# A change to a kernel

A Trainium2 kernel in raw Bass. Each change is traced through the code before it is run; then its result is given, and at the end why.

## The inputs

From the reference program:

~~~python
D_MODEL = 1024
BATCH = 1
SEQ = 2048
DEPTH = 1
MLA_HEADS = 4
QK_NOPE_DIM = 128
QK_ROPE_DIM = 64
QK_DIM = QK_NOPE_DIM + QK_ROPE_DIM
V_HEAD_DIM = 128
Q_LORA_RANK = 512
KV_LORA_RANK = 256
MLA_WIDTH = MLA_HEADS * V_HEAD_DIM
ROPE_THETA = 10000.0
Q_BLOCK = 128
POOL_WINDOWS = (2, 4, 8, 16)
POOL_GROUPS = len(POOL_WINDOWS)
POOL_WIDTH = D_MODEL - MLA_WIDTH
POOL_GROUP_DIM = POOL_WIDTH // POOL_GROUPS
MIX_WIDTH = MLA_WIDTH + POOL_WIDTH
IN_SPLITS = (Q_LORA_RANK, KV_LORA_RANK, QK_ROPE_DIM, MLA_WIDTH, POOL_WIDTH, POOL_WIDTH)
IN_WIDTH = sum(IN_SPLITS)
RMS_EPS = 1e-6
LN_EPS = 1e-5
N_META = 16
MIX_WIDTH_2 = D_MODEL
ATTN_WIDTH = MIX_WIDTH_2 // 2
HGRN_WIDTH = MIX_WIDTH_2 - ATTN_WIDTH
ATTN_HEADS = 8
ATTN_HEAD_DIM = ATTN_WIDTH // ATTN_HEADS
KV_RANK = 128
IDX_HEADS = 4
IDX_DIM = 64
TOPK_MAX = 256
HGRN_EXPAND = 128
HGRN_HEADS = HGRN_WIDTH // HGRN_EXPAND
HGRN_CHUNK = 64
REL_BUCKETS = 32
REL_MAX_DIST = 128
DN_ALPHA = (2 * DEPTH) ** 0.25
EPS = 1e-6
def setup_inputs(seed=0):
    out = dict(first_inputs(seed))
    for name, value in second_inputs(seed + 1).items():
        if name != "x":
            out[name + "_2"] = value
    return out
def setup_inputs(seed=0):
    import zlib
    import numpy as np
    out = dict(_drawn_inputs(seed))
    spreads = {}
    factors = {'q_norm_g': 8.0,
     'w_uq': 3.011,
     'kv_norm_g': 8.0,
     'pool_scale': 3.042,
     'ln_b': 2.718,
     'meta_tokens_2': 7.056,
     'rel_bias_2': 8.0,
     'kv_norm_g_2': 8.0,
     'hgrn_norm_g_2': 2.89,
     'ln_b_2': 2.676}
    for name, (base, spread) in spreads.items():
        noise = np.random.default_rng([zlib.crc32(name.encode()), seed]).standard_normal(out[name].shape)
        drawn = base * np.exp(spread * noise) if base else spread * noise
        out[name] = __import__('jax').numpy.asarray(drawn.astype(out[name].dtype))
    for name, factor in factors.items():
        out[name] = (out[name] * factor).astype(out[name].dtype)
    return out
~~~

## The kernel

This version passes the check below. Parts that the changes do not touch are left out, as marked.

~~~python
import concourse.bass as bass
import numpy as np
from concourse import mybir
from contextlib import ExitStack
D = 1024
S = 2048
P = 128
KC = D // P
TB = 512
G = S // TB
NB = S // P
BG = TB // P
# ... lines 13 to 15 left out
QK_DIM = 192
# ... lines 17 to 24 left out
H3 = 4
LEVELS = (64, 32, 16, 8, 4, 2, 1)
NEAR = 2 * P
ROUNDS = 24
# ... lines 29 to 40 left out
NVEC = _at
# ... lines 42 to 69 left out
    for st in mla_steps(g):
# ... lines 71 to 105 left out
def index_rows(g, blocks):
# ... lines 107 to 144 stand in the diff
    last = plain.index(("decayed", g, 1))
    total = sum(weight_of_step(st) for st in plain[first + 1:last])
    passed, r = 0.0, 0
    for n, st in enumerate(plain):
        yield st
        if n == first:
            yield ("range", g, st[2])
# ... lines 152 to 158 stand in the diff
                due -= 1
        if st[0] == "index_row" and st[3] == len(index_chunks(BG * g + st[2])) - 1 and n < first:
            yield ("range", g, st[2])
        if n == last:
            yield ("ranked", g)
    assert r == 2 * ROUNDS
def tiles_of(step):
    kind, g = step[0], step[1]
    if kind == "level":
# ... lines 168 to 175 stand in the diff
        return [("h_t", *step[1:], e) for e in range(2)]
    if kind == "index_row":
        return [("index", BG * g + step[2], step[3], h) for h in range(HI)]
    if kind in ("2square", "2scale", "2store", "begun", "range", "bracket", "round", "ranked", "h_inverse"):
# ... lines 180 to 185 left out
def far_chunks(i):
    n = keys_of(i) - near_width(i)
    return [(c, min(TB, n - c)) for c in range(0, n, TB)]
# ... lines 189 to 191 left out
def needs_topk(i):
    return keys_of(i) > TOPK
# ... lines 194 to 203 left out
PAIRS = H2 // 2
# ... lines 205 to 207 left out
def attention_steps(g):
# ... lines 209 to 219 stand in the diff
        yield from [("turn", u, e, c) for e in range(2) for c in range(min(2, count))]
        if p == PAIRS - 1:
            yield ("meta_turn", i)
        for c in range(max(1, count - 1)):
            if c > 0:
                yield from [("turn", u, e, c + 1) for e in range(2)]
            last = c == max(1, count - 1) - 1
# ... lines 227 to 240 left out
def tiles_of_attention(g):
    units = pair_units(g)
    for st in attention_steps(g):
# ... lines 244 to 251 left out
        elif st[0] == "meta_turn":
# ... lines 253 to 258 stand in the diff
    users = [v for v in range(u) if slot_no(g, v) == slot_no(g, u)]
# ... lines 260 to 276 left out
        for step in second_steps(g):
# ... lines 278 to 285 left out
    kind = name[0]
# ... lines 287 to 290 left out
    if kind in ("xq", "gate_a", "u", "gate_b"):
        return ("w_in_q", 4 * ("xq", "gate_a", "u", "gate_b").index(kind) + name[2])
    if kind in ("q_nope", "q_rope"):
# ... lines 294 to 298 left out
    if kind in SECOND_CHUNKS:
# ... lines 300 to 318 left out
def program(nc, A, out_t):
# ... lines 320 to 328 left out
    with ctx:
        def sem(name):
            return ctx.enter_context(nc.semaphore(name))
        def alloc(stack, name, shape, dt=f32):
            return stack.enter_context(nc.sbuf_tensor(name, shape, dt))
        ring = [alloc(ctx, f"weights{i}", [P, KC * P]) for i in range(SLOTS)]
        ident = alloc(ctx, "ident", [P, P])
        ones = alloc(ctx, "ones", [P, P])
        vec = alloc(ctx, "vec", [P, NVEC])
        eps = alloc(ctx, "eps", [P, 2])
        even_odd = [alloc(ctx, f"group_{n}", [P, KC, TB]) for n in ("even", "odd")]
        y_all = alloc(ctx, "y_all", [P, KC, TB])
        probs = alloc(ctx, "probs", [P, 2 * S])
        prob_t = alloc(ctx, "prob_t", [P, PT_SLOTS, TB])
        gate = alloc(ctx, "gate", [P, 4, TB])
        std = alloc(ctx, "std", [P, TB])
        rstd = alloc(ctx, "rstd", [P, TB])
        tmp = alloc(ctx, "tmp", [P, 2, TB])
        o_sb = alloc(ctx, "o_sb", [P, TB])
# ... lines 348 to 372 left out
        two = ExitStack()
        kh = alloc(two, "kh", [P, G, PAIRS, TB])
        v2 = alloc(two, "v2", [P, NB, TB])
        qa = alloc(two, "qa", [P, 4, TB])
        pt_last = alloc(two, "pt_last", [P, TB])
        wi = alloc(two, "wi", [P, BG, HI])
        bias = alloc(two, "bias", [P, H2, NEAR])
        state = alloc(two, "state", [P, H3, P])
# ... lines 381 to 396 left out
        m2 = alloc(two, "m2", [P, 2, H2])
        sums2 = alloc(two, "sums2", [P, 2, H2])
        lb = alloc(two, "lb", [P, 2, H3])
# ... lines 400 to 405 stand in the diff
        spread_1 = prob_t[:, 0, :].rearrange("p (n q) -> p n q", q=QUAD)
# ... lines 407 to 409 left out
        hf, hk, hb, hqb = (probs[:, n * 1024:(n + 1) * 1024].rearrange("p (e t) -> p e t", e=2) for n in range(4))
        ki = gate[:, :, :].rearrange("p j t -> p (j t)")
        qi = prob_t[:, 0:2, :]
        INDEX_END = 2 * S - 5 * P
        c_g = index[:, INDEX_END:INDEX_END + TB]
# ... lines 415 to 434 left out
        kd_t = prob_t[:, 0:2, :]
        def x_of(g):
            return even_odd[g % 2]
        def y_of(g):
# ... lines 439 to 444 stand in the diff
            return x_of(g)[:, 0:4, :].rearrange("p k t -> p (k t)").rearrange("p (h n) -> p h n", h=H2)
# ... lines 446 to 463 left out
        tile_ready = sem("tile_ready")
# ... lines 465 to 470 left out
        dve_step = sem("dve_step")
# ... lines 472 to 494 left out
        std_read = sem("std_read")
        c_normed = sem("c_normed")
        lb_arg = sem("lb_arg")
        lb_exp = sem("lb_exp")
        f_made = sem("f_made")
        f_log = sem("f_log")
# ... lines 501 to 503 left out
        lev_made = sem("lev_made")
# ... lines 505 to 510 stand in the diff
        counted = sem("counted")
# ... lines 512 to 526 left out
        gates_made = sem("gates_made")
# ... lines 528 to 537 left out
            def step(eng, ins):
                count[0] += 1
                ins.then_inc(semaphore, 1)
                eng.wait_ge(semaphore, count[0])
# ... lines 542 to 544 left out
        def wait_tile(eng, *name):
            eng.wait_ge(tile_ready, T[name] + 1)
        def wait_drained(eng, *name):
            n = T[name]
            eng.wait_ge(drained[n % RING], n // RING + 1)
        def bank(*name):
            return banks[T[name] % RING]
        def drains(ins, *name):
            ins.then_inc(drained[T[name] % RING], 1)
# ... lines 554 to 572 left out
        def normalise(tag, g, dve, step, V):
# ... lines 574 to 578 left out
            else:
                V.reciprocal(rstd[:], std[:]).then_inc(std_read, 1)
                dve.wait_ge(std_read, N_STD[g] + 1)
            V.tensor_tensor(x_t[:], x_t[:], rstd[:].unsqueeze(1).broadcast_to([P, KC, TB]), ALU.mult).then_inc(scaled, 1)
# ... lines 583 to 589 left out
        def wait_y_free(eng, g):
            if g > 0:
                wait_tile(eng, "2var", g - 1)
            else:
# ... lines 594 to 608 stand in the diff
        def _(sp):
            first_constants = ((vec[:], A["vec"]), (pos_qi, A["pos_q"]), (pos_k4_i, A["pos_k4"]), (pos_i, A["pos_k"].broadcast_to([P, S])),
                               (w_ukv, A["w_ukv"]), (ident[:], A["ident"]), (pool_w[:], A["pool_w"]), (pool_cnt[:], A["pool_cnt"]))
# ... lines 612 to 670 left out
        def _(pool):
# ... lines 672 to 702 left out
            for g in range(G):
# ... lines 704 to 708 left out
                for j in range(4):
# ... lines 710 to 712 left out
                    for s in range(j + 1):
# ... lines 714 to 716 left out
                        dst = u_sum[:, s % 2, :]
# ... lines 718 to 729 left out
            for g in range(G):
# ... lines 731 to 735 left out
                for pair in range(2):
                    pool.wait_ge(f_summed, 2 * g + pair + 1)
                    for k, w in enumerate(LEVELS):
# ... lines 739 to 742 left out
                        mid = b[:, :, w - 1:w].broadcast_to([P, 2 * TB // (2 * w), w])
                        pool.tensor_tensor(e[:, :, 0:w], mid, b[:, :, 0:w], ALU.subtract).then_inc(lev_diff, 1)
                        pool.tensor_tensor(e[:, :, w:2 * w], b[:, :, w:2 * w], mid, ALU.subtract).then_inc(lev_diff, 1)
# ... lines 746 to 752 stand in the diff
                    wn = near_width(i)
# ... lines 754 to 761 left out
        def _(act):
# ... lines 763 to 875 left out
            def relus(i, c):
                wide_ = index_chunks(i)[c][1]
                for h in range(HI):
# ... lines 879 to 882 left out
                    drains(A_(tmp[:, m % 2, 0:wide_], bank("index", i, c, h)[:, 0:wide_], ACT.Relu,
                              scale=DH2 ** -0.5), "index", i, c, h)
# ... lines 885 to 896 left out
            def decays(g, pair):
                he = he_of(g)
                act.wait_ge(lev_made, level_no(g, pair, len(LEVELS) - 1))
                step(act, A_(decay[:], hb.rearrange("p e (b t) -> p e b t", b=BG)[:, :, :, P - 1], ACT.Exp))
                A_(he[1], hb, ACT.Exp).then_inc(lev_exp, 1)
                act.wait_ge(lev_diff, 15 * (2 * g + pair + 1))
                A_(he[0], he[0], ACT.Exp).then_inc(lev_exp, 1)
            def act_level(g, pair, lev):
                he = he_of(g)
# ... lines 906 to 911 stand in the diff
                    kind = st[0]
# ... lines 913 to 923 stand in the diff
                        gain_and_store("2", st[1], out_t, stored2)
                    elif kind == "round":
                        signs_of(g, st[2], st[3])
                    elif kind == "hq":
                        h = st[2]
                        wait_tile(act, *st)
                        if h == 2:
# ... lines 931 to 937 stand in the diff
                    elif kind == "2var":
                        act.wait_ge(std_read, N_STD[g - 1])
                        root(st, D, 1)
                    elif kind == "gate_h":
                        wait_y_free(act, g)
                        wait_tile(act, *st)
                        drains(A_(y_of(g)[:, 4 + st[2], :], bank(*st)[:], ACT.Copy), *st)
                    elif kind == "gate2":
# ... lines 946 to 948 left out
                        drains(A_(gate[:, st[2], :], bank(*st)[:], ACT.Copy), *st)
                    elif kind == "i":
                        wait_tile(act, *st)
                        drains(A_(h_i[:, st[2], :], bank(*st)[:], ACT.Copy), *st)
                    elif kind == "index_row":
                        relus(BG * g + st[2], st[3])
                    elif kind == "c":
                        wait_tile(act, *st)
                        step(act, A_(o_sb[:], bank(*st)[:], ACT.Square))
# ... lines 958 to 970 stand in the diff
                        drains(A_(kh[:, g, st[2], :], bank(*st)[:], ACT.Copy), *st)
                    elif kind == "level":
# ... lines 973 to 975 left out
                    elif kind == "decayed":
                        pair = st[2]
                        for b in range(BG):
# ... lines 979 to 1003 stand in the diff
                units = pair_units(g)
                for st in attention_steps(g):
                    kind = st[0]
                    if kind == "turn":
# ... lines 1008 to 1012 left out
                        if m >= 2:
# ... lines 1014 to 1019 stand in the diff
# ... lines 1020 to 1028 left out
                    elif kind == "meta_turn":
# ... lines 1030 to 1033 left out
                        drains(A_(pm_t[:], bank("pm_t", i)[:, 0:P], ACT.Copy), "pm_t", i)
# ... lines 1035 to 1041 left out
            for c in range(KC):
                act.wait_ge(tail_scaled, c + 1)
                A_(x_t[:, c, :], x_t[:, c, :], ACT.Identity, scale=vec[:, gain + c:gain + c + 1],
                   bias=vec[:, shift + c:shift + c + 1]).then_inc(x_out, 1)
        @block.vector
        def _(dve):
# ... lines 1048 to 1162 left out
                            wait_tile(dve, "score", i, h, r)
                            drains(V.tensor_tensor_reduce(out=probs_1[n % 2][:, r * TB:(r + 1) * TB], in0=bank("score", i, h, r)[:],
                                                          in1=mask[:, i % 2, r * TB:(r + 1) * TB], scale=1.0, scalar=-HUGE,
                                                          op0=ALU.add, op1=ALU.max, accum_out=stat[:, r:r + 1]), "score", i, h, r)
# ... lines 1167 to 1243 left out
            dve.wait_ge(f_log, 1)
# ... lines 1245 to 1248 left out
            V.tensor_tensor(me3, mb3[:, :, META - 1:META].broadcast_to([P, H3, META]), mb3, ALU.subtract).then_inc(lev_diff_meta, 1)
# ... lines 1250 to 1253 left out
            drains(V.tensor_copy(state[:], bank("m_u")[:].rearrange("p (h v) -> p h v", h=H3)), "m_u")
# ... lines 1255 to 1257 left out
            for j in range(4):
# ... lines 1259 to 1270 stand in the diff
                    for b in range(BG):
                        src = hf[:, e, b * P:(b + 1) * P]
                        ins = V.tensor_tensor_scan(hb[:, e, b * P:(b + 1) * P], src, src, 0.0, ALU.add, ALU.bypass)
# ... lines 1274 to 1278 left out
            def invert_heads(g, pair):
# ... lines 1280 to 1293 stand in the diff
                dst = index_of(i)[:, at:at + wide_]
# ... lines 1295 to 1299 left out
                for h in range(HI):
# ... lines 1301 to 1304 left out
                    if h == 0:
                        V.tensor_scalar(dst, src, w, None, ALU.mult).then_inc(index_added, 1)
# ... lines 1307 to 1385 left out
            def beside(i, p):
# ... lines 1387 to 1391 left out
            def decayed(g, pair, lev):
# ... lines 1393 to 1397 left out
            for g in range(G):
                he, ha, near = he_of(g), ha_of(g), near_of(g)
                for st in second_steps(g):
# ... lines 1401 to 1403 left out
                    elif kind == "2scale":
                        normalise("2", st[1], dve, step, V)
# ... lines 1406 to 1411 stand in the diff
                        if pair == 0 and g > 0:
                            wait_y_free(dve, g)
                            step(dve, V.memset(ha, 0.0))
                        for e in range(2):
                            wait_drained(dve, "hq", g, 2 * pair + e)
# ... lines 1417 to 1425 stand in the diff
                            step(dve, V.tensor_copy(ki[e * DH2:(e + 1) * DH2, g * TB:(g + 1) * TB], bank(*st)[0:DH2, :]))
                        drains(V.tensor_copy(o_sb[DH2:P, :], bank(*st)[DH2:P, :]), *st)
# ... lines 1428 to 1434 left out
                    elif kind == "level":
# ... lines 1436 to 1438 left out
                        if lev == len(LEVELS):
                            lev_wait(g, pair, len(LEVELS))
# ... lines 1441 to 1443 left out
                        for e in range(2):
                            wait_tile(dve, "level", g, pair, lev, e)
# ... lines 1446 to 1459 left out
                            drains(V.copy_predicated(*later), "level", g, pair, lev, e)
# ... lines 1461 to 1468 left out
                    elif kind == "round":
                        if st[2] > 0 and st[3] == 0:
                            halve(g, st[2] - 1)
# ... lines 1472 to 1502 stand in the diff
                        i = st[1]
# ... lines 1504 to 1507 left out
                        if i == 0:
                            drains(V.tensor_tensor(s_meta[:], src, bias[:, :, P - META:P], ALU.add), "score_m", i)
# ... lines 1510 to 1531 left out
                    elif kind == "exp":
                        u = st[1]
                        i, p = units[u]
                        last = len(far_chunks(i)) + 1
# ... lines 1536 to 1587 left out
        def _(pe):
            M = nc.tensor.matmul
            done = [0]
            def claim(*name):
                assert T[name] == done[0]
                done[0] += 1
                n = T[name]
                if n >= RING:
                    pe.wait_ge(drained[n % RING], n // RING)
# ... lines 1597 to 1778 left out
            ins.then_inc(tile_ready, 1)
            pe.wait_ge(t5_here, 32)
            for j in range(4):
                claim("t5", j)
                M(bank("t5", j)[:], anti, index[:, j * TB:(j + 1) * TB], start=True, stop=True).then_inc(tile_ready, 1)
            def index_scores(i, c):
                b = i % BG
                at, wide_ = index_chunks(i)[c]
                for h in range(HI):
                    claim("index", i, c, h)
# ... lines 1789 to 1794 stand in the diff
                    claim("h_t", g, pair, e)
                    for b in range(BG):
                        ins = nc.tensor.transpose(bank("h_t", g, pair, e)[:, b * P:(b + 1) * P],
                                                  head_inv[:, e, b:b + 1].broadcast_to([P, P]), ident[:])
                    ins.then_inc(tile_ready, 1)
            for g in range(G):
                wait_x(pe, g, G + 2 * (g // 2))
                he, ha = he_of(g), ha_of(g)
                for st in second_steps(g):
# ... lines 1804 to 1810 left out
                    elif kind == "i":
                        b = st[2]
                        claim(*st)
                        for k in range(KC):
                            w = weights(("w_i", (g,), k // 2))
                            ins = M(bank(*st)[:], x_of(g)[:, k, b * P:(b + 1) * P], w[:, (k % 2) * TB:(k % 2 + 1) * TB],
                                    start=(k == 0), stop=(k == KC - 1))
                        ins.then_inc(tile_ready, 1)
# ... lines 1819 to 1832 stand in the diff
                        wait_drained(pe, "ki", g)
                        claim(*st)
# ... lines 1835 to 1837 left out
                        ins.then_inc(tile_ready, 1)
                    elif kind == "level":
# ... lines 1840 to 1842 left out
                        for e in range(2):
                            claim(*st, e)
                            for b in range(BG):
                                cols = slice(b * P, (b + 1) * P)
# ... lines 1847 to 1857 left out
                    elif kind == "decayed":
                        pair = st[2]
                        pe.wait_ge(lev_made, level_no(g, pair, len(LEVELS) + 1) + 1)
                        for b in range(BG):
                            name = ("kd_t", g, pair, b)
                            claim(*name)
                            for e in range(2):
                                ins = nc.tensor.transpose(bank(*name)[:, e * P:(e + 1) * P], he[0][:, e, b * P:(b + 1) * P], ident[:])
                            ins.then_inc(tile_ready, 1)
                        for e in range(2):
# ... lines 1868 to 1901 stand in the diff
                    wait_drained(pe, "qa", g, j)
                    wait_drained(pe, "kh", g, j)
                for b in range(BG):
                    wait_drained(pe, "v2", g, b)
                units = pair_units(g)
                for st in attention_steps(g):
# ... lines 1908 to 1963 left out
                    elif kind == "meta_turn":
# ... lines 1965 to 1967 left out
                        nc.tensor.transpose(bank("pm_t", i)[:, 0:P], p_meta[:], ident[:]).then_inc(tile_ready, 1)
                    elif kind == "meta_value":
                        i = st[1]
                        wait_drained(pe, "pm_t", i)
                        for p in range(PAIRS):
# ... lines 1973 to 1978 stand in the diff
                        i = st[1]
# ... lines 1980 to 1983 left out
                        ins.then_inc(tile_ready, 1)
                pe.wait_ge(y2_made, BG * (g + 1))
                pe.wait_ge(h_free, H3 * (g + 1))
# ... lines 1987 to 2011 left out
    for pair in range(2):
# ... lines 2013 to 2075 left out
~~~

## The check

Each version is built for the chip and then run in the instruction-level simulator with its race detector on. The run must end, and the outputs must be finite and agree with the reference within bounds. A version can fail by a data race, a semaphore race, a deadlock, NaN or inf, wrong values, a read of memory that it has not written, or a refusal by the build. The simulator fills memory that was never written with NaN and refuses most reads of bytes that still belong to an earlier tile. The race detector takes semaphore waits and drains, with what follows from them, as order. Queue order serves between TensorE's matmuls and transposes, except in the row-tile case below; on another engine it does not order a compute instruction's write after an earlier compute instruction's read, whatever the distance. It also counts as data races, when nothing orders them, two engines on one PSUM bank and 32-partition quadrant, reads included; two matmuls from different row tiles of one tiling mode into one bank and quadrant; and two Pool instructions in which different Q7 cores both read or both write the same 16 partitions, the cores being counted from each operand's start partition. A wait on an engine's compute instruction covers its earlier compute instructions. Most reads of SBUF or PSUM bytes last written under another tensor's name are refused, padding included.

## Change 1, to the kernel above

~~~diff
--- before.py
+++ after.py
@@ -107,38 +107,42 @@
     return [("index_row", g, b, c) for b in blocks if needs_topk(BG * g + b) for c in range(len(index_chunks(BG * g + b)))]
 def spread(rows, n):
     return [rows[len(rows) * k // n:len(rows) * (k + 1) // n] for k in range(n)]
-def heads_steps(g, pair, fillers, beside):
+def level_steps(g, pair, fillers):
     yield ("begun", g, pair)
     for lev in range(len(LEVELS) + 1):
         yield from fillers[lev]
         yield ("level", g, pair, lev)
-    if pair == 0:
-        yield ("c_sq", g)
+def chunk_steps(g, pair, turning, adding):
     yield ("decayed", g, pair)
-    for b in range(BG):
-        yield ("chunk", g, pair, b)
-        yield from beside[b]
-    yield ("h_norm", g, pair)
+    yield ("o_h", g, pair, 0)
+    yield from turning
+    yield from [("u_h", g, pair, b) for b in range(BG)]
+    yield from adding
+    yield from [("o_h", g, pair, b) for b in range(1, BG)]
 def plain_steps(g):
-    kh = [[("kh", g, b)] for b in range(BG)]
-    v2 = [[("v2", g, b)] for b in range(BG)]
-    gate_h = [[("c", g)]] + [[("gate_h", g, j)] for j in range(3)]
+    kh = [("kh", g, b) for b in range(BG)]
+    v2 = [("v2", g, b) for b in range(BG)]
     norm = {k: [(k, g - 1)] if g > 0 else [] for k in ("2mean", "2square", "2var", "2scale", "2store")}
     first, last = spread(index_rows(g, (0, 1)), 4), spread(index_rows(g, (2, 3)), 4)
     yield from [("ki", g), *norm["2mean"], ("qi", g, 0), ("qi", g, 1), *norm["2square"], ("wi", g), ("f", g, 0), *norm["2var"], *first[0],
                 *norm["2scale"], ("f", g, 1), *first[1], ("hq", g, 0), *norm["2store"], *first[2], ("hq", g, 1), *first[3]]
-    yield from heads_steps(g, 0, [[("i", g, b)] + last[b] for b in range(BG)] + gate_h, v2)
-    yield from [("f", g, 2), ("h_inverse", g, 0), ("f", g, 3), ("h_turn", g, 0), ("hq", g, 2), ("hq", g, 3), ("gate_h", g, 3)]
-    yield from heads_steps(g, 1, [[("qa", g, j)] for j in range(4)] + [[("gate2", g, j)] for j in range(4)], kh)
-WEIGHT_OF_STEP = {"f": 7.0, "hq": 7.0, "gate_h": 7.0, "gate2": 7.0, "qa": 7.0, "c": 7.0, "level": 2.0, "chunk": 3.0,
-                  "decayed": 2.0, "h_norm": 3.0, "v2": 1.0}
-UNWEIGHTED = (("gate_h", 3), ("hq", 3), ("qa", 0))
+    yield from level_steps(g, 0, [[("i", g, b)] + last[b] for b in range(BG)]
+                           + [[("c", g)], [("gate_h", g, 0), ("c_sq", g)], [("gate_h", g, 1)], [("gate_h", g, 2)]])
+    yield ("f", g, 2)
+    yield from chunk_steps(g, 0, v2[0:2], [("f", g, 3)])
+    yield from v2[2:4] + [("c_turn", g), ("hq", g, 2), ("h_norm", g, 0), ("hq", g, 3), ("h_inverse", g, 0), ("gate_h", g, 3)]
+    yield from level_steps(g, 1, [[], [("gate2", g, 0), ("h_turn", g, 0)]] + [[("gate2", g, j)] for j in range(1, 4)]
+                           + [[("qa", g, j)] for j in range(3)])
+    yield ("qa", g, 3)
+    yield from chunk_steps(g, 1, kh[0:2], kh[2:4])
+WEIGHT_OF_STEP = {"f": 7.0, "hq": 7.0, "gate_h": 7.0, "gate2": 7.0, "qa": 7.0, "c": 7.0, "level": 2.0, "h_norm": 1.0}
+UNWEIGHTED = (("gate_h", 3), ("hq", 3))
+CLOSED = ("decayed", "o_h", "u_h", "v2", "kh", "c_sq", "c_turn", "h_inverse")
 def weight_of_step(st):
     return 0.0 if (st[0], st[2:]) in [(kind, (j,)) for kind, j in UNWEIGHTED] else WEIGHT_OF_STEP.get(st[0], 0.0)
 def held(plain, n):
     st, after = plain[n], plain[n + 1]
-    return any(a[0] == "c_sq" or (a[0] == "level" and a[2] == 0 and a[3] == len(LEVELS)) for a in (st, after)) \
-        or (st[0] == "level" and st[2] == 0 and st[3] == len(LEVELS) - 1)
+    return any(a[0] == "level" and a[3] == len(LEVELS) for a in (st, after)) or (st[0] == "level" and st[3] == len(LEVELS) - 1)
 def second_steps(g):
     plain = list(plain_steps(g))
     first = max(n for n, st in enumerate(plain) if st[0] == "index_row")
@@ -152,7 +156,7 @@
             yield ("bracket", g)
         if first < n < last:
             passed += weight_of_step(st)
-            due = 0 if held(plain, n) else 2 * ROUNDS if st[0] not in ("decayed", "chunk", "v2", "kh") else 1
+            due = 0 if held(plain, n) or st[0] in CLOSED else 2 * ROUNDS
             while due > 0 and r < 2 * ROUNDS and passed >= (r + 0.5) * total / (2 * ROUNDS):
                 yield ("round", g, r // 2, r % 2)
                 r += 1
@@ -168,8 +172,8 @@
         return [(*step, e) for e in range(2)]
     if kind == "decayed":
         return [("kd_t", *step[1:], b) for b in range(BG)]
-    if kind == "chunk":
-        return [("o_h", *step[1:]), ("u_h", *step[1:])]
+    if kind == "c_turn":
+        return [("c_t", g)]
     if kind == "h_norm":
         return [("h_sq", *step[1:])]
     if kind == "h_turn":
@@ -209,11 +213,14 @@
     units = pair_units(g)
     def scores(u):
         i, p = units[u]
-        return ([("meta_score", i)] if p == 0 else []) + [("score", u, c) for c in range(len(far_chunks(i)) + 1)] + [("exp", u)]
+        return ([("meta_score", i)] if p == 0 else []) + [("score", u, c) for c in range(len(far_chunks(i)) + 1)] \
+            + ([("h_norm", g, 1)] if u == 0 else []) + [("exp", u)]
     for u in range(LEAD[g]):
         yield from scores(u)
-        if u == 0 and g >= 2:
-            yield ("heads", g)
+        if u == 0:
+            yield ("h_inverse", g, 1)
+            if g >= 2:
+                yield ("heads", g)
     for u, (i, p) in enumerate(units):
         count = prob_tiles(i)
         ahead = scores(u + LEAD[g]) if u + LEAD[g] < len(units) else []
@@ -253,6 +260,8 @@
             yield ("pm_t", st[1])
         elif st[0] == "shares":
             yield ("share_t", st[1])
+        elif st[0] == "h_norm":
+            yield ("h_sq", g, 1)
         elif st[0] == "heads":
             yield from [("h_t", g, 1, e) for e in range(2)]
 def last_user(g, u):
@@ -400,6 +409,8 @@
         head_std = alloc(two, "head_std", [P, 2, BG])
         head_inv = alloc(two, "head_inv", [P, 2, BG])
         decay = alloc(two, "decay", [P, 2, BG])
+        c_std = alloc(two, "c_std", [P, BG])
+        c_inv = alloc(two, "c_inv", [P, BG])
         two.close()
         probs_1 = probs[:, 0:S], probs[:, S:2 * S]
         turned_1 = lat[:, :, :].rearrange("p j t -> p (j t)").rearrange("p (k q) -> p k q", k=NB)
@@ -439,6 +450,14 @@
             return y_all
         def he_of(g):
             return y_of(g)[:, 0:2, :], kh[:, g, 0:2, :]
+        def forget_of(g, pair):
+            return he_of(g)[0] if pair else hf
+        def outputs_of(pair):
+            return hb if pair else qa[:, 0:2, :]
+        def squares_of_heads(pair):
+            return hk if pair else qa[:, 2:4, :]
+        def state_of(pair, e, b):
+            return hk[:, e, (b - 1) * P:b * P] if 0 < b < BG else state[:, 2 * pair + e, :]
         def ha_of(g):
             return y_of(g)[:, 2:4, :]
         def near_of(g):
@@ -505,6 +524,7 @@
         h_free = sem("h_free")
         o_squared = sem("o_squared")
         heads_inverse = sem("heads_inverse")
+        c_inverse = sem("c_inverse")
         u_meta = sem("u_meta")
         lev_diff_meta = sem("lev_diff_meta")
         index_added = sem("index_added")
@@ -594,15 +614,7 @@
                 wait_tile(eng, "1var", G - 1)
         def level_no(g, pair, k):
             return (2 * g + pair) * (len(LEVELS) + 2) + k
-        C_STD, N_STD = {}, {}
-        reads = 1
-        for g in range(G):
-            for st in second_steps(g):
-                if st[0] == "c_sq":
-                    C_STD[g] = reads
-                    reads += 1
-            N_STD[g] = reads
-            reads += 1
+        N_STD = {g: 1 + g for g in range(G)}
         def halved(ap, w):
             return ap.rearrange("p e (n t) -> p (e n) t", t=2 * w)
         @block.sync
@@ -746,7 +758,7 @@
                     pool.wait_ge(lev_made, level_no(g, pair, len(LEVELS)))
                     b, e = halved(hb, P // 2), halved(he[0], P // 2)
                     pool.tensor_tensor(e, b[:, :, P - 1:P].broadcast_to([P, 2 * BG, P]), b, ALU.subtract).then_inc(lev_diff, 1)
-                wait_tile(pool, "gate2", g, 3)
+                wait_tile(pool, "qa", g, 3)
                 for b in range(BG):
                     i = BG * g + b
                     pool.wait_ge(sel_made, i + 1)
@@ -906,6 +918,16 @@
                 if lev < len(LEVELS):
                     act.wait_ge(lev_diff, 15 * (2 * g + pair) + 2 * (lev + 1))
                     A_(he[lev % 2], he[lev % 2], ACT.Exp).then_inc(lev_exp, 1)
+            def gates_and_roots(g, pair):
+                gates = y_of(g)[:, 4:7, :] if pair == 0 else y_of(g)[:, 7, :]
+                for j in (range(3) if pair == 0 else (3,)):
+                    wait_drained(act, "gate_h", g, j)
+                A_(gates, gates, ACT.Silu).then_inc(gates_made, 1)
+                wait_tile(act, "h_sq", g, pair)
+                if 2 * g + pair > 0:
+                    act.wait_ge(heads_inverse, 2 * g + pair)
+                drains(A_(head_std[:].rearrange("p e b -> p (e b)"), bank("h_sq", g, pair)[:, 0:2 * BG], ACT.Sqrt,
+                          scale=1.0 / P, bias=eps[:, 0:1]), "h_sq", g, pair)
             for g in range(G):
                 he = he_of(g)
                 for st in second_steps(g):
@@ -913,11 +935,11 @@
                     if kind == "f":
                         h = st[2]
                         if h == 2:
-                            wait_tile(act, "u_h", g, 0, BG - 1)
+                            wait_tile(act, "kd_t", g, 0, BG - 1)
                         elif h == 0 and g == 0:
                             act.wait_ge(u_meta, 2)
                         wait_tile(act, *st)
-                        drains(A_(hf[:, h % 2, :], bank(*st)[:], ACT.Sigmoid), *st)
+                        drains(A_(forget_of(g, h // 2)[:, h % 2, :], bank(*st)[:], ACT.Sigmoid), *st)
                     elif kind == "2square":
                         squares_of("2", st[1], y_of(g))
                     elif kind == "2store":
@@ -931,7 +953,7 @@
                             act.wait_ge(lev_made, level_no(g, 1, 0))
                         if h % 2 == 0:
                             act.wait_ge(f_made, 2 + 2 * g + h // 2)
-                            A_(hf, hf, ACT.Ln).then_inc(f_log, 1)
+                            A_(hf, forget_of(g, h // 2), ACT.Ln).then_inc(f_log, 1)
                         drains(A_(hqb[:, h % 2, :], bank(*st)[:], ACT.Silu), *st)
                     elif kind == "begun":
                         act_level(g, st[2], 0)
@@ -958,13 +980,16 @@
                         drains(A_(c_g, bank(*st)[:], ACT.Copy, scale=vec[:, VEC["kv_g2"]:VEC["kv_g2"] + 1]), *st)
                     elif kind == "c_sq":
                         wait_tile(act, *st)
-                        act.wait_ge(std_read, C_STD[g])
-                        drains(A_(std[:], bank(*st)[:], ACT.Sqrt, scale=1.0 / P, bias=eps[:, 0:1]), *st)
+                        if g > 0:
+                            act.wait_ge(c_inverse, g)
+                        drains(A_(c_std[:], bank(*st)[:, 0:BG], ACT.Sqrt, scale=1.0 / P, bias=eps[:, 0:1]), *st)
                     elif kind == "v2":
                         wait_tile(act, *st)
-                        drains(A_(v2[:, BG * g + st[2], :], bank(*st)[:], ACT.Copy), *st)
+                        act.wait_ge(c_inverse, g + 1)
+                        drains(A_(v2[:, BG * g + st[2], :], bank(*st)[:], ACT.Copy, scale=c_inv[:, st[2]:st[2] + 1]), *st)
                     elif kind == "qa":
                         wait_tile(act, *st)
+                        act.wait_ge(h_free, H3 * g + 2)
                         drains(A_(qa[:, st[2], :], bank(*st)[:], ACT.Copy, scale=DH2 ** -0.5), *st)
                     elif kind == "kh":
                         wait_tile(act, *st)
@@ -979,25 +1004,18 @@
                             wait_tile(act, "kd_t", g, pair, b)
                             drains(A_(kd_t[:, b // 2, (b % 2) * 256:(b % 2) * 256 + 256], bank("kd_t", g, pair, b)[:, 0:256],
                                       ACT.Copy), "kd_t", g, pair, b)
-                    elif kind == "chunk":
+                    elif kind == "o_h":
                         pair, b = st[2], st[3]
-                        wait_tile(act, "o_h", g, pair, b)
-                        drains(A_(hb[:, :, b * P:(b + 1) * P], bank("o_h", g, pair, b)[:, 0:256].rearrange("p (e t) -> p e t", e=2),
-                                  ACT.Copy, scale=P ** -0.5), "o_h", g, pair, b)
+                        o_heads = outputs_of(pair)
+                        wait_tile(act, *st)
+                        drains(A_(o_heads[:, :, b * P:(b + 1) * P], bank(*st)[:, 0:256].rearrange("p (e t) -> p e t", e=2),
+                                  ACT.Copy, scale=P ** -0.5), *st)
+                        if b == BG - 1:
+                            for a in range(BG):
+                                wait_drained(act, "o_h", g, pair, a)
+                            A_(squares_of_heads(pair), o_heads, ACT.Square).then_inc(o_squared, 1)
                     elif kind == "h_norm":
-                        pair = st[2]
-                        for b in range(BG):
-                            wait_drained(act, "o_h", g, pair, b)
-                        A_(hk, hb, ACT.Square).then_inc(o_squared, 1)
-                        gates = y_of(g)[:, 4:7, :] if pair == 0 else y_of(g)[:, 7, :]
-                        for j in (range(3) if pair == 0 else (3,)):
-                            wait_drained(act, "gate_h", g, j)
-                        A_(gates, gates, ACT.Silu).then_inc(gates_made, 1)
-                        wait_tile(act, "h_sq", g, pair)
-                        if 2 * g + pair > 0:
-                            act.wait_ge(heads_inverse, 2 * g + pair)
-                        drains(A_(head_std[:].rearrange("p e b -> p (e b)"), bank("h_sq", g, pair)[:, 0:2 * BG], ACT.Sqrt,
-                                  scale=1.0 / P, bias=eps[:, 0:1]), "h_sq", g, pair)
+                        gates_and_roots(g, 0)
                 for j in range(4):
                     wait_drained(act, "gate2", g, j)
                 A_(gate[:], gate[:], ACT.Silu).then_inc(gates_made, 1)
@@ -1014,6 +1032,8 @@
                             act.wait_ge(pv2_done, m - 1)
                         drains(A_(prob_slots[2 * (m % 2) + e][:, 0:wide_], bank("p2_t", i, 2 * p + e, c)[:, 0:wide_], ACT.Copy),
                                "p2_t", i, 2 * p + e, c)
+                    elif kind == "h_norm":
+                        gates_and_roots(g, 1)
                     elif kind == "exp":
                         u = st[1]
                         i, p = units[u]
@@ -1259,12 +1279,18 @@
                 wait_tile(dve, "t5", j)
                 drains(V.tensor_copy(bias[:, 2 * j:2 * j + 2, :], bank("t5", j)[:].rearrange("p (h n) -> p h n", h=2)), "t5", j)
             def forgets(g, pair):
+                f = forget_of(g, pair)
                 for e in range(2):
                     h = 2 * pair + e
                     wait_drained(dve, "f", g, h)
-                    step(dve, V.tensor_scalar(hf[:, e, :], hf[:, e, :], lb[:, 1, h:h + 1], lb[:, 0, h:h + 1], ALU.mult, ALU.add))
-                step(dve, V.tensor_scalar(hk, hf, -1.0, 1.0, ALU.mult, ALU.add))
-                V.tensor_scalar(hf, hf, 1e-19, None, ALU.max).then_inc(f_made, 1)
+                    step(dve, V.tensor_scalar(f[:, e, :], f[:, e, :], lb[:, 1, h:h + 1], lb[:, 0, h:h + 1], ALU.mult, ALU.add))
+                if pair == 0:
+                    step(dve, V.tensor_scalar(hk, f, -1.0, 1.0, ALU.mult, ALU.add))
+                V.tensor_scalar(f, f, 1e-19, None, ALU.max).then_inc(f_made, 1)
+            def keeps(g):
+                dve.wait_ge(f_made, 2 + 2 * g + 1)
+                wait_tile(dve, "o_h", g, 0, BG - 1)
+                step(dve, V.tensor_scalar(hk, forget_of(g, 1), -1.0, 1.0, ALU.mult, ALU.add))
             def sums(g, pair):
                 dve.wait_ge(f_log, 2 + 2 * g + pair)
                 for e in range(2):
@@ -1280,14 +1306,15 @@
                 wait_drained(dve, "h_sq", g, pair)
                 V.reciprocal(head_inv[:], head_std[:]).then_inc(heads_inverse, 1)
             def finish_heads(g, pair):
-                dve.wait_ge(gates_made, 3 * g + 1 + pair)
+                dve.wait_ge(gates_made, 3 * g + 1 + 2 * pair)
+                o_heads = outputs_of(pair)
                 for e in range(2):
                     h = 2 * pair + e
                     wait_tile(dve, "h_t", g, pair, e)
-                    drains(V.tensor_tensor(hb[:, e, :], hb[:, e, :], bank("h_t", g, pair, e)[:], ALU.mult), "h_t", g, pair, e)
+                    drains(V.tensor_tensor(o_heads[:, e, :], o_heads[:, e, :], bank("h_t", g, pair, e)[:], ALU.mult), "h_t", g, pair, e)
                     wait_drained(dve, "h_t", g, pair, e)
                     hg = VEC["hgrn_g"]
-                    V.scalar_tensor_tensor(out=y_of(g)[:, 4 + h, :], in0=hb[:, e, :], scalar=vec[:, hg:hg + 1],
+                    V.scalar_tensor_tensor(out=y_of(g)[:, 4 + h, :], in0=o_heads[:, e, :], scalar=vec[:, hg:hg + 1],
                                            in1=y_of(g)[:, 4 + h, :], op0=ALU.mult, op1=ALU.mult).then_inc(h_free, 1)
             def add_index(i, c):
                 at, wide_ = index_chunks(i)[c]
@@ -1406,6 +1433,8 @@
                     elif kind == "f" and st[2] % 2 == 1:
                         forgets(g, st[2] // 2)
                     elif kind == "hq" and st[2] % 2 == 0:
+                        if st[2] == 2:
+                            keeps(g)
                         sums(g, st[2] // 2)
                     elif kind == "begun":
                         pair = st[2]
@@ -1417,9 +1446,11 @@
                         decayed(g, pair, 0)
                     elif kind == "c_sq":
                         wait_drained(dve, *st)
-                        V.reciprocal(rstd[:], std[:]).then_inc(std_read, 1)
-                        dve.wait_ge(std_read, C_STD[g] + 1)
-                        V.tensor_tensor(c_g, c_g, rstd[:], ALU.mult).then_inc(c_normed, 1)
+                        V.reciprocal(c_inv[:], c_std[:]).then_inc(c_inverse, 1)
+                    elif kind == "c_turn":
+                        wait_tile(dve, "v2", g, BG - 1)
+                        wait_tile(dve, "c_t", g)
+                        drains(V.tensor_tensor(c_g, c_g, bank("c_t", g)[:], ALU.mult), "c_t", g)
                     elif kind == "ki":
                         wait_tile(dve, *st)
                         for e in range(2):
@@ -1472,31 +1503,33 @@
                         count(g, st[2], st[3])
                     elif kind == "ranked":
                         halve(g, ROUNDS - 1)
-                    elif kind == "chunk":
+                    elif kind == "u_h":
                         pair, b = st[2], st[3]
-                        name = ("u_h", g, pair, b)
-                        wait_tile(dve, *name)
+                        wait_tile(dve, *st)
                         for e in range(2):
-                            h = 2 * pair + e
-                            ins = V.scalar_tensor_tensor(out=state[:, h, :], in0=state[:, h, :], scalar=decay[:, e, b:b + 1],
-                                                         in1=bank(*name)[:, e * P:(e + 1) * P], op0=ALU.mult, op1=ALU.add)
+                            ins = V.scalar_tensor_tensor(out=state_of(pair, e, b + 1), in0=state_of(pair, e, b), scalar=decay[:, e, b:b + 1],
+                                                         in1=bank(*st)[:, e * P:(e + 1) * P], op0=ALU.mult, op1=ALU.add)
                             if e == 0:
                                 step(dve, ins)
-                        drains(ins, *name)
-                        if pair == 1 and needs_topk(BG * g):
-                            for part in range((SELECT_PARTS - 1) * b // BG, (SELECT_PARTS - 1) * (b + 1) // BG):
+                        drains(ins, *st)
+                        wait_drained(dve, *st)
+                    elif kind == "o_h":
+                        if st[2] == 1 and needs_topk(BG * g):
+                            for part in range((SELECT_PARTS - 1) * st[3] // BG, (SELECT_PARTS - 1) * (st[3] + 1) // BG):
                                 select(BG * g, part)
                     elif kind == "h_inverse":
                         invert_heads(g, st[2])
                     elif kind == "h_turn":
                         finish_heads(g, st[2])
                 units = pair_units(g)
+                wait_tile(dve, "o_h", g, 1, BG - 1)
                 for part in range(SELECT_PARTS - 1 if needs_topk(BG * g) else 0, SELECT_PARTS):
                     select(BG * g, part)
-                invert_heads(g, 1)
                 for st in attention_steps(g):
                     kind = st[0]
-                    if kind == "heads":
+                    if kind == "h_inverse":
+                        invert_heads(g, 1)
+                    elif kind == "heads":
                         finish_heads(g, 1)
                         dve.wait_ge(h_free, H3 * (g + 1))
                     elif kind == "meta_score":
@@ -1789,6 +1822,13 @@
                     half = slice(h % 2 * DH2, (h % 2 + 1) * DH2)
                     M(bank("index", i, c, h)[:, 0:wide_], qi[half, h // 2, b * P:(b + 1) * P], ki[half, at:at + wide_],
                       start=True, stop=True).then_inc(tile_ready, 1)
+            def squares_of_pair(g, pair):
+                pe.wait_ge(o_squared, 2 * g + pair + 1)
+                claim("h_sq", g, pair)
+                for k in range(2 * BG):
+                    ins = M(bank("h_sq", g, pair)[:, k:k + 1], squares_of_heads(pair)[:, k // BG, (k % BG) * P:(k % BG + 1) * P], ones[:, 0:1],
+                            start=True, stop=True)
+                ins.then_inc(tile_ready, 1)
             def turn_heads(g, pair):
                 pe.wait_ge(heads_inverse, 2 * g + pair + 1)
                 for e in range(2):
@@ -1819,14 +1859,23 @@
                     elif kind == "c_sq":
                         wait_drained(pe, "c", g)
                         claim(*st)
-                        M(bank(*st)[:], ones[:], o_sb[:], start=True, stop=True).then_inc(tile_ready, 1)
+                        for b in range(BG):
+                            ins = M(bank(*st)[:, b:b + 1], o_sb[:, b * P:(b + 1) * P], ones[:, 0:1], start=True, stop=True)
+                        ins.then_inc(tile_ready, 1)
+                    elif kind == "c_turn":
+                        pe.wait_ge(c_inverse, g + 1)
+                        claim("c_t", g)
+                        for b in range(BG):
+                            ins = nc.tensor.transpose(bank("c_t", g)[:, b * P:(b + 1) * P], c_inv[:, b:b + 1].broadcast_to([P, P]), ident[:])
+                        ins.then_inc(tile_ready, 1)
                     elif kind == "kh":
                         w = weights(("w_uk", g))
+                        wait_drained(pe, "c_t", g)
                         claim(*st)
                         M(bank(*st)[:], w[:, st[2] * P:(st[2] + 1) * P], c_g, start=True, stop=True).then_inc(tile_ready, 1)
                     elif kind == "v2":
                         w = weights(("w_uv", g))
-                        pe.wait_ge(c_normed, g + 2)
+                        wait_drained(pe, "c", g)
                         claim(*st)
                         M(bank(*st)[:], c_g[:, st[2] * P:(st[2] + 1) * P], w[:, 0:TB], start=True, stop=True).then_inc(tile_ready, 1)
                     elif kind == "wi":
@@ -1868,34 +1917,30 @@
                             wait_drained(pe, "level", g, pair, len(LEVELS), e)
                         for b in range(BG):
                             wait_drained(pe, "i", g, b)
-                    elif kind == "chunk":
+                    elif kind == "o_h":
                         pair, b = st[2], st[3]
-                        cols = slice(b * P, (b + 1) * P)
                         if b > 0:
                             wait_drained(pe, "u_h", g, pair, b - 1)
-                        claim("o_h", g, pair, b)
+                        claim(*st)
                         for e in range(2):
                             h = 2 * pair + e
-                            dst = bank("o_h", g, pair, b)[:, e * P:(e + 1) * P]
+                            dst = bank(*st)[:, e * P:(e + 1) * P]
+                            cols = slice(b * P, (b + 1) * P)
                             M(dst, h_i[:, b, h * P:(h + 1) * P], ha[:, e, cols], start=True, stop=False)
-                            ins = M(dst, state[:, h, :], hf[:, e, cols], start=False, stop=True)
+                            ins = M(dst, state_of(pair, e, b), hf[:, e, cols], start=False, stop=True)
                         ins.then_inc(tile_ready, 1)
+                    elif kind == "u_h":
+                        pair, b = st[2], st[3]
                         wait_drained(pe, "kd_t", g, pair, b)
-                        claim("u_h", g, pair, b)
+                        claim(*st)
                         for e in range(2):
                             h = 2 * pair + e
-                            ins = M(bank("u_h", g, pair, b)[:, e * P:(e + 1) * P],
+                            ins = M(bank(*st)[:, e * P:(e + 1) * P],
                                     kd_t[:, b // 2, (b % 2) * 256 + e * P:(b % 2) * 256 + (e + 1) * P],
                                     h_i[:, b, h * P:(h + 1) * P], start=True, stop=True)
                         ins.then_inc(tile_ready, 1)
                     elif kind == "h_norm":
-                        pair = st[2]
-                        pe.wait_ge(o_squared, 2 * g + pair + 1)
-                        claim("h_sq", g, pair)
-                        for k in range(2 * BG):
-                            ins = M(bank("h_sq", g, pair)[:, k:k + 1], hk[:, k // BG, (k % BG) * P:(k % BG + 1) * P], ones[:, 0:1],
-                                    start=True, stop=True)
-                        ins.then_inc(tile_ready, 1)
+                        squares_of_pair(g, 0)
                     elif kind == "h_turn":
                         turn_heads(g, st[2])
                 for j in range(PAIRS):
@@ -1973,6 +2018,8 @@
                             ins = M(o_acc[i % 2][:, p * P:(p + 1) * P], v_meta[:, p * P:(p + 1) * P], pm_t[:],
                                     start=False, stop=(p == PAIRS - 1), skip_group_check=True)
                         ins.then_inc(pvm_done, 1)
+                    elif kind == "h_norm":
+                        squares_of_pair(g, 1)
                     elif kind == "heads":
                         turn_heads(g, 1)
                     elif kind == "shares":
~~~

### Trace

1. Hunks in order.
- Step lists: `heads_steps` becomes `level_steps` and `chunk_steps`; `chunk` splits into `o_h` and `u_h`; `c_turn` is new; weights, `CLOSED` and `held` change.
- `tiles_of`: `c_turn` gives one tile `c_t`; `o_h` and `u_h` give their own.
- Attention: `h_norm` of pair 1 moves between the scores and `exp` of unit 0, followed by `h_inverse`.
- Buffers: `c_std` and `c_inv`, [P, BG]; `forget_of`, `outputs_of`, `squares_of_heads` and `state_of` alias he[0], hf, hb, hk, qa and state.
- Semaphores: `c_inverse` is added; `std_read` loses the `C_STD` counts; `c_normed` loses its per-g increments.
- Pool waits for `qa` 3 instead of `gate2` 3.
- ACT: `gates_and_roots`, `f` into `forget_of`, `v2` scaled by `c_inv`, `qa` waiting on `h_free`, squares moved to `o_h` 3.
- DVE: `forgets`, `keeps`, `finish_heads`, `c_sq`, `c_turn`, `u_h`, `select`.
- PE: `squares_of_pair`, column sums for `c_sq`, `c_turn`, split chunks.

2. Does `std_read` still count right? `N_STD = 1 + g`. For g=1, `2var` waits for 1 and `normalise` of g=0 waits for 2, its own increment. The removed `C_STD` increments took their waits with them, so the sequence 1, 2, 3, 4 has no gap.

3. Can `f` 2 deadlock? ACT now waits for `kd_t` g,0,3, which PE issues after `f` 2. PE needs `lev_made` for the decayed products, and these need ACT's `decays`. ACT's printed `decayed` branch holds only the `kd_t` copies, so `decays` is not there; its call line is left out, with the unprinted `level` body the only evident place. With `f2` as tile n, `kd_t` 3 is n+4, and its claim asks for n+4-RING drained: RING of 5 or more never asks for `f2` itself. The value of RING is left out; there are 8 PSUM banks and `o_acc[i % 2]` holds two accumulators beside the ring, which points to at most 6. RING=4 would hang here, while 5 and 6 do not.

4. The new use of he[0] for pair 1's forget values: pair 0's last PE readers are the `kd_t` transposes, and ACT's `wait_tile(act, "kd_t", g, 0, BG - 1)` covers them. `Ln` then writes hf. Its last PE readers are `o_h` 0..3 of pair 0, and ACT has waited for tile `o_h` 3 earlier in its own stream.

5. Is qa free for pair 0's heads? Its former readers are PE scores of g-1; ACT writes after tile `o_h` g,0,0, which PE issues later. PE matmuls complete in program order. The later `qa` copies wait for `h_free >= 4g+2`, both heads of `finish_heads(g, 0)`. That also follows the PE's `h_sq` read of qa[:, 2:4], through `heads_inverse`.

6. The c path. `c_sq` writes BG columns into one bank and `c_std` takes them; the rewrite waits for `c_inverse >= g`. `v2` waits for `c_inverse >= g+1`, and PE's `v2` waits for the drained `c`. `c_turn` on DVE waits for `v2` 3 and `c_t` before it rescales `c_g`, and `kh` waits for the drained `c_t`. Next trip, the reciprocal follows `c_sq` g+1 drained, hence ACT's earlier `v2` and PE's earlier `c_t`.

7. `gates_made` counts: pair 0 gives 3g+1, gate2 3g+2, pair 1 3g+3. `finish_heads` waits for `3 * g + 1 + 2 * pair`, that is 3g+1 and 3g+3. These match.

8. The state chain for pair 0. `state_of(0, e, b)` puts b=1..3 in hk columns (b-1)*128. The first write, `u_h` 0, follows tile `u_h` 0, which follows `kd_t` drained, thus the decayed products that read hk. `u_h` 3 reads hk columns 256:384 and writes state; `wait_drained(dve, *st)` finishes it on DVE. `keeps` later overwrites hk on the same engine, after that wait and after tile `o_h` 3. Pair 0's squares go to qa, away from hk. No conflict is left.

9. The state chain for pair 1. Here `squares_of_heads(1)` is hk itself. ACT at `o_h` g,1,3 runs `A_(squares_of_heads(pair), o_heads, ACT.Square)`, writing all of hk. DVE's `u_h` g,1,3 reads `state_of(1, e, 3)` = hk[:, e, 256:384]. What puts that read before the write?
- ACT waits for tile `o_h` 3 and for its own `o_h` drains.
- PE before `o_h` 3 has `wait_drained(pe, "u_h", g, pair, b - 1)`, that is `u_h` 2, not 3.
- `u_h` 3's inputs are PE's bank, decay and hk. Nothing on the ACT side names its drain.

10. Does the ring close it by accident? Tiles after `u_h` 3 (call it t) are kh2 t+1, kh3 t+2, `o_h` 1 t+3, `o_h` 2 t+4 and `o_h` 3 t+5. The claim of `o_h` 3 waits for t+5-RING drained. With RING=6 that is t-1, `u_h` 2 again; with RING=5 it is t and would close the gap. PSUM has 8 banks of 2 KiB per partition, and [P, 512] fp32 accumulators take one each, so two leave six for the ring. The constant itself is unprinted.

11. Other orders that could reach ACT: rounds run only for `first < n < last`, with `last` the `decayed` step of pair 1, so no `counted` wait of a round falls after `u_h` 3. ACT's `kh` copies wait only for PE tiles, and DVE's `select` parts after `u_h` are not awaited in ACT's printed `o_h` lines. DVE's later wait on `o_h` 3 orders DVE behind PE, the wrong direction.

12. Remaining places. The attention `h_sq` claim has a tile in `tiles_of_attention` at the same position as the PE step. `head_inv` is rewritten for pair 1 only after `h_sq` g,1 drained, later than PE's `h_t` g,0. Whether unit 0's scores overlap hk depends on slot lines left out.

13. Weighing. The counters, the c path and pair 0's aliases close. The unordered pair is DVE's `u_h` g,1,3 read of hk against ACT's Square write into hk, present already at g=0 with a ring of six. Actual timing would usually favour the read, so values may stay right, but the detector goes by waits. The forecast is a data race, with the unprinted ring size as the main doubt.

Verdict before the run: it fails with a data race (chance of passing: 34 in 100).

### Result

The version failed with a data race.

~~~text
RaceCondition: Single-core race (core 0)
WRITE(probs) without proper synchronization with prior op READ(probs) which is DVE instruction #1936, but this WRITE is only synchronized with DVE instructions through #1935.
Prior Instruction I-9200 : DVE TensorScalarPtr wait:S[tile_ready]>=601 out=[dt.float32@state_set+256:[[512, 128], [1, 128]]] in=[dt.float32@probs_set+1280:[[4096, 128], [1, 128]], dt.float32@decay_set+3:[[8, 128], [1, 1]], dt.float32@bank0_set:[[512, 128], [1, 128]]] op0=AluOpType.mult reverse0=False op1=AluOpType.add reverse1=False apply_transpose=False is_tensor_scalar_addr=False is_scalar_tensor_tensor=True is_tensor_tensor_scan=False negate_second_output=False  update:S[dve_step]++1
Current Instruction I-2660 : ACT Activation wait:S[drained5]>=101 out=[dt.float32@probs_set+1024:[[4096, 128], [1, 1024]]] in=[dt.float32@probs_set+2048:[[4096, 128], [1, 1024]], 0, 1, 0] func=ActivationFunctionType.Square  update:S[o_squared]++1
~~~

## Trying a fix

Step 9 found this fault. DVE #1936 is the e=0 read of `u_h` 3 (`probs_set+1280`, `tile_ready` >= 601); I-2660 is ACT's Square into hk from `probs_set+1024`. Its `drained5` >= 101 names `o_h` 3 with a ring of six. ACT must wait for `u_h` 3's drain.

~~~diff
--- before.py
+++ after.py
@@ -1014,4 +1014,5 @@
                             for a in range(BG):
                                 wait_drained(act, "o_h", g, pair, a)
+                            wait_drained(act, "u_h", g, pair, BG - 1)
                             A_(squares_of_heads(pair), o_heads, ACT.Square).then_inc(o_squared, 1)
                     elif kind == "h_norm":
~~~

The drain of `u_h` 3 sits on the e=1 update, which follows the e=0 step, so the new wait orders both reads of hk before the Square. DVE reaches `u_h` 3 without needing this Square, so no cycle appears, and the next increment of that semaphore follows a claim that waited for this one. The remaining doubt is a second fault hidden so far, likely in the moved `select` parts or in unit 0's scores beside hk. Chance of passing: 66 in 100.

The patched version passed the check.

The run confirms that the added wait ends the race and that the check finds no second fault; the patched version was not run on a chip. The wait cures the fault: pair 1's last hk reads now precede the Square. It stands outside any test of `pair`, so it also holds pair 0's Square into qa, where it is not needed, and gives up that overlap with `u_h` 3. The rest of the change stands.

## Why change 1 failed

The rule is that a write must be ordered, by a wait or by a chain of waits, after every earlier read of its bytes on another engine. Of DVE's work, a wait on a tile passes on only what PE itself waited for, and before `o_h` 3 that ends at `u_h` 2. In the kernel before the change, `state` held every stage, so no chunk update read hk when ACT squared into it.

On a chip the engines run independently, and the Trainium skill's architecture page calls unsynchronised access to one memory a real hazard. A late read would corrupt the carried state; timing probably favours the read (not run).

The trace in hindsight. The forecast of a data race was right. Steps 9 and 10 decided it and hold: the first found the unordered pair, the second showed that a ring of six does not order it.

Step 10 left the ring size open, and step 3 rested on it too; `drained5` shows a ring of at least six, which settles both, the deadlock doubt of step 3 included. Step 3's place for `decays` and step 12's slot overlap rested on left-out lines; the run of the patched version shows that neither fails the check. The trace claimed no second fault, and none showed.

To carry over. When a scratch buffer is reused to hold intermediate states in a chain, check that the next write over it is ordered, directly or through other waits, after the last stage's read, since a consumer's wait may reach only the stage before it.
